# A change to a kernel

A Trainium2 kernel in raw Bass. Each change is traced through the code before it is run; then its result is given, and at the end why.

## The inputs

From the reference program:

~~~python
D_MODEL = 1024
BATCH = 1
SEQ = 512
DEPTH = 2
CTX_LEN = 256
GRID_W = 64
HEAD_DIM = 64
N_HEADS_A = (D_MODEL // 2) // HEAD_DIM
N_KV_A = N_HEADS_A // 4
GQA_GROUP = N_HEADS_A // N_KV_A
WINDOW = 128
BLOCK = 128
BAND = BLOCK + 2 * WINDOW
CONV_CH = D_MODEL // 4
CONV_W = 3
DIFF_DIM = 32
N_HEADS_C = (D_MODEL // 4) // (2 * DIFF_DIM)
N_EXPERTS = 16
EXPERT_FF = D_MODEL
CAPACITY_FACTOR = 2
ROPE_THETA = 10000.0
EPS = 1e-6
NEG_INF = -1e30
A_Q = N_HEADS_A * HEAD_DIM
A_KV = N_KV_A * HEAD_DIM
C_QK = N_HEADS_C * 2 * DIFF_DIM
C_V = N_HEADS_C * 2 * DIFF_DIM
PROJ_SPLITS = (A_Q, A_KV, A_KV, CONV_CH, CONV_CH, CONV_CH, C_QK, C_QK, C_V)
PROJ_DIM = A_Q + 2 * A_KV + 3 * CONV_CH + 2 * C_QK + C_V
MIX_DIM = A_Q + CONV_CH + C_V
kernel_name = 'hybrid_parallel_heads_ec_moe_dit'
_drawn_inputs = setup_inputs
def setup_inputs(seed: int = 0) -> dict:
    key = jax.random.key(seed)
    ks = jax.random.split(key, 20)
    D = D_MODEL
    f32 = jnp.float32
    def nrm(k, shape, s):
        return jax.random.normal(k, shape, f32) * s
    return {
        'x': nrm(ks[0], (BATCH, SEQ, D), 1.0),
        'c': nrm(ks[1], (BATCH, D), 1.0),
        'ctx': nrm(ks[2], (BATCH, CTX_LEN, D), 1.0),
        'c_ctx': nrm(ks[3], (D,), 1.0),
        'w_ada': nrm(ks[4], (DEPTH, D, 6 * D), 0.5 * D ** -0.5),
        'b_ada': nrm(ks[5], (DEPTH, 6 * D), 0.02),
        'norm1': 1.0 + nrm(ks[6], (DEPTH, D), 0.02),
        'norm2': 1.0 + nrm(ks[7], (DEPTH, D), 0.02),
        'w_in': nrm(ks[8], (DEPTH, D, PROJ_DIM), D ** -0.5),
        'w_out': nrm(ks[9], (DEPTH, MIX_DIM, D), MIX_DIM ** -0.5),
        'attn_sink': nrm(ks[10], (DEPTH, N_HEADS_A), 0.5),
        'conv_w': nrm(ks[11], (DEPTH, CONV_W, CONV_CH), CONV_W ** -0.5),
        'diff_lambda': nrm(ks[12], (DEPTH, 4, DIFF_DIM), 0.1),
        'diff_subln': 1.0 + nrm(ks[13], (DEPTH, 2 * DIFF_DIM), 0.02),
        'router': nrm(ks[14], (DEPTH, D, N_EXPERTS), D ** -0.5),
        'w_gate': nrm(ks[15], (DEPTH, N_EXPERTS, D, EXPERT_FF), D ** -0.5),
        'w_up': nrm(ks[16], (DEPTH, N_EXPERTS, D, EXPERT_FF), D ** -0.5),
        'w_down': nrm(ks[17], (DEPTH, N_EXPERTS, EXPERT_FF, D), EXPERT_FF ** -0.5),
        'norm_final': 1.0 + nrm(ks[18], (D,), 0.02),
    }
def setup_inputs(seed=0):
    import zlib
    import numpy as np
    out = dict(_drawn_inputs(seed))
    spreads = {}
    factors = {'norm1': 5.367,
     'norm2': 6.235,
     'attn_sink': 8.0,
     'diff_subln': 190.915,
     'norm_final': 23.819,
     'diff_lambda': 2.739}
    for name, (base, spread) in spreads.items():
        noise = np.random.default_rng([zlib.crc32(name.encode()), seed]).standard_normal(out[name].shape)
        drawn = base * np.exp(spread * noise) if base else spread * noise
        out[name] = __import__('jax').numpy.asarray(drawn.astype(out[name].dtype))
    for name, factor in factors.items():
        out[name] = (out[name] * factor).astype(out[name].dtype)
    return out
~~~

## The kernel

This version passes the check below. Parts that the changes do not touch are left out, as marked.

~~~python
import math
from contextlib import ExitStack
import numpy as np
import concourse.bass as bass
from concourse import mybir
F32 = mybir.dt.float32
F32R = mybir.dt.float32r
BF16 = mybir.dt.bfloat16
U32 = mybir.dt.uint32
# ... lines 10 to 15 stand in the diff
EPS = 1e-6
MASKED = -1e30
RING = 12
SLOT = 2048
HEAD = 64
DIFF = 32
CAPACITY_FACTOR = 2
# ... lines 23 to 25 left out
def rope_tables(seq):
    pos = np.arange(seq)
    parts = []
    for dim in (HEAD, DIFF):
        half = dim // 2
        inv = (np.float32(ROPE_THETA) ** (-np.arange(0, half, 2, dtype=np.float32) / np.float32(half))).astype(np.float32)
        cos, sin = [], []
        for axis in ((pos // GRID_W).astype(np.float32), (pos % GRID_W).astype(np.float32)):
            ang = (axis[:, None] * inv[None, :]).astype(np.float32)
# ... lines 35 to 40 left out
def by_partition(w, rows, cols=None):
# ... lines 42 to 44 left out
    w = w.reshape(*lead, k // (rows * P), rows, P, n // cols, cols)
    w = np.moveaxis(w, -2, -5) if cols < n else w[..., 0, :]
    return np.ascontiguousarray(np.swapaxes(w, -3, -2))
def small_columns(c, c_ctx, norm1, norm2, conv_w, diff_subln, b_ada, attn_sink, diff_lambda):
    rows = [a.reshape(-1, P) for a in (c, c_ctx, norm1, norm2, conv_w, np.tile(diff_subln, (1, 2)), b_ada)]
    flat = [np.broadcast_to(a.reshape(1, -1), (P, a.size)) for a in (attn_sink, diff_lambda)]
    return np.ascontiguousarray(np.concatenate([a.T for a in rows] + flat, 1))
def build_program(nc, x, ctx, w_ada, w_adat, c_rows, w_in, w_out, router, w_gate, w_up, w_down, norm_final, small_in, rope, numbers, out):
    DEPTH, D = w_ada.shape[0], x.shape[2]
# ... lines 54 to 56 left out
    SEQ, CTX = x.shape[1], ctx.shape[1]
    NX, NC = SEQ // P, CTX // P
    NB = NX + NC
    T = NB * P
# ... lines 61 to 64 left out
    CAPX, CAPC = CAPACITY_FACTOR * SEQ // NE, CAPACITY_FACTOR * CTX // NE
    CAP = CAPX + CAPC
    HW = D // (2 * HEAD)
    NKV = HW // 4
    PAIRS = HW // 2
    HD = D // (8 * DIFF)
    NG = 2 * HD
    assert (D, F, KD, NX, NC, NE, HW, HD, PROJ) == (1024, 1024, 8, 4, 2, 16, 8, 4, 2304)
# ... lines 73 to 75 left out
    def sb(name, shape, dt=F32):
        return es.enter_context(nc.sbuf_tensor(name, shape, dt))
    def sem(name):
        return es.enter_context(nc.semaphore(name))
    res = nc.dram_tensor("residual", (T, D), F32, kind="Internal").ap()
    xnd = nc.dram_tensor("normed_rows", (T, D), F32, kind="Internal").ap()
    silu_row = nc.dram_tensor("silu_row", (1, D), F32, kind="Internal").ap()
    ring = sb("ring", [P, RING, SLOT])
    arena_at = nc.sbuf_base
    arena = sb("arena", [P, 25360])
    BIG = 7680
    def area(off, *dims):
        n = int(np.prod(dims))
        ap = arena[:, off:off + n]
        if len(dims) == 2:
            ap = ap.rearrange("p (a b) -> p a b", a=dims[0])
        return ap
    hT = area(0, 8, T)
    convo = area(6144, 2, T)
    products = area(6144, 3 * D // 2).bitcast(BF16).rearrange("p (a k) -> p a k", a=3)
# ... lines 96 to 104 stand in the diff
    PT += [ring[:, 11, 768 * n:768 * n + 768].rearrange("p (a m) -> p a m", a=6) for n in range(2)]
    dout = ring[:, 10, 0:2 * T].rearrange("p (c m) -> p c m", c=2)
    WK = BIG + 14592
    ropet = area(WK, NX, 192)
    rtmp = area(WK + 768, 512)
    rq = [area(WK + 1280 + 512 * n, 512) for n in range(2)]
    kraw = area(WK + 2304, P)
    rk = [area(WK + 2432 + 2 * P * n, 2 * P) for n in range(2)]
    kprod = area(WK + 2944, P)
    PADX, PADC = SEQ + 2, CTX + 2
    upad = area(BIG + 16134, 2, PADX + PADC)
    n_x = [area(BIG + 8448 + D * n, D) for n in range(3)]
    n_n = [area(BIG + 8448 + 3072 + D * n, D) for n in range(2)]
    n_j = area(BIG + 8448 + 5120, D)
    o_x = [area(BIG + D * n, D) for n in range(3)]
    o_n = [area(BIG + 3072 + D * n, D) for n in range(2)]
    o_h = [area(BIG + 5120 + D * n, 8, P) for n in range(2)]
    g1row = [area(BIG + 7168, D), area(BIG + 8192, D)]
    o_t = area(BIG + 9216, D)
    held = [area(8192 + D * t, D) for t in range(NX)]
    h_n = [area(BIG + 9216 - D * n, D) for n in range(2)]
    MOE1 = BIG + 5120
    onehot = area(BIG + 4608, NX * P)
    spare = [area(MOE1 + 1536, D), area(MOE1, D)]
    xg = [area(BIG + 10240, D), area(MOE1 + 1536, D)]
    sg = [area(BIG + 12032, F), area(MOE1 + 2560, 512)]
    hrow = [area(BIG + 13056, F), area(MOE1 + 3072, 512)]
    yg = [area(BIG + 14080, D), area(MOE1 + 3584, 512)]
# ... lines 133 to 139 stand in the diff
    EXTRA = [LATE, [BIG + 10240, BIG + 12288, BIG + 14336] + LATE[0:4]]
    EARLY = [0, 3]
    assert DEPTH == 2
    ident = sb("ident", [P, P])
    identb = sb("identb", [P, P], BF16)
    masks = sb("masks", [P, 2, P], BF16)
    halves = sb("halves", [P, 2])
# ... lines 147 to 161 left out
    lamp = sb("lamp", [P, DEPTH, 2, DIFF])
# ... lines 163 to 166 left out
    smx = sb("smx", [P, 3, 8])
# ... lines 168 to 189 left out
    psum = es.enter_context(nc.psum_tensor("psum", [P, 4096], F32))
    def bank(b, n=512, off=0):
        return psum[:, b * 512 + off:b * 512 + off + n]
    units = []
    where = {}
    def plan(key, srcs):
        where[key] = len(units)
        units.extend(srcs)
    def ada_units(l, g):
        return [(w_ada[l, g, h], 4) for h in range(2)]
    def win_units(l):
        order = [0, 1, 2, 6, 7, 8, 3, 5, 4]
        return [(w_in[l, j], 8) for j in order]
# ... lines 203 to 209 stand in the diff
    assert LONG_CHUNK + LONG_CHUNKS == 4 * GROUPS
    for g in range(HEAD_GROUPS):
        plan(("ada", 0, g), ada_units(0, g))
    for l in range(DEPTH):
        win_all = win_units(l)
        plan(("winA", l), win_all[0:3])
        plan(("winD", l), win_all[3:6])
        for tile in range(3):
            plan(("winC", l, tile), win_all[6 + tile:7 + tile])
        plan(("wout", l), wout_units(l))
# ... lines 220 to 223 left out
    ada_landed = [sem(f"ada_landed{s}") for s in range(ADA_SLOTS)]
# ... lines 225 to 230 left out
    free = sem("ring_free")
# ... lines 232 to 234 left out
    def long_place(l, m):
        turn, u = divmod(m, TURN[l])
        if u < RING:
            n = where[("exp", l)] + u
            return ring[:, n % RING, :], landed[n % RING], 16 * (n // RING + 1 + turn)
        x = u - RING
        at = EXTRA[l][x]
        if l == 0:
            return arena[:, at:at + SLOT], extra_landed[EARLY[1] + x], 16 * (turn + 1)
        loads = len(range(RING + x - EARLY[1], UNITS_E * NE, TURN[0])) if x >= EARLY[1] else 0
        return arena[:, at:at + SLOT], extra_landed[x], 16 * (turn + 1 + loads)
    def spent(n):
        beside = UNITS_E * NE - len(range(where[("exp", 0)], where[("winA", 1)]))
        return n + beside * (n >= where[("winA", 1)])
    def slot(n, k):
        return ring[:, n % RING, :].rearrange("p (k m) -> p k m", k=k)
    def long_slot(l, j):
        return ring[:, (where[("wout", l)] + j) % RING, :].rearrange("p (a k) -> p a k", a=2)
    def c_row(l, s):
        return long_slot(l, LONG_SLOTS)[:, s, :]
    def long_streams(l):
# ... lines 256 to 263 stand in the diff
        e.wait_ge(landed[n % RING], 16 * (n // RING + 1))
    s_const = sem("const_made")
    s_cload = sem("const_loaded")
    s_rout = sem("router_loaded")
    s_lamr = sem("lambdas_loaded")
    s_cs = sem("silu_ready")
# ... lines 270 to 298 left out
    def nq(l):
        return NB if l < DEPTH - 1 else NX
    class Step:
        pass
    def attention(l):
        steps = []
        for kind in "DW":
            for b in range(nq(l)):
                for n in range(HD):
                    st = Step()
                    st.kind, st.b, st.n, st.i = kind, b, n, len(steps)
# ... lines 310 to 316 stand in the diff
                    st.width = st.keys + (kind == "W")
                    st.pair = b * 2 + n // 2 if kind == "D" else 2 * nq(l) + b * 4 + n
                    st.closes = kind == "W" or n % 2 == 1
                    st.pt = [st.i % 4] if kind == "D" else [2 * (st.i % 2), 2 * (st.i % 2) + 1]
                    steps.append(st)
# ... lines 322 to 327 stand in the diff
        return 3584
    SUMS_AT, GAIN_AT = 2, 5
    def gain_chunk(l, st):
        c = st.i - 4 * nq(l) - GAIN_AT
        return divmod(c, 2) if st.kind == "W" and 0 <= c < 2 * nq(l) else None
    def sums_here(l, st):
# ... lines 334 to 357 left out
    def signals(l):
        n = nq(l)
        s = dict.fromkeys("xn rt nt hd ha kvc ta ke vdc tb kde".split(), NB)
        s |= dict.fromkeys("pa pb".split(), NB - 1)
        s |= dict.fromkeys("rope ropeb".split(), NX)
        s |= dict.fromkeys("qe qde x1 ort orc oxn ot od oa lp lc lg".split(), n)
        s |= dict.fromkeys("S nm exp".split(), 16 * n)
        s |= dict.fromkeys("rc scaled T c4".split(), 8 * n)
# ... lines 366 to 370 left out
        s |= dict.fromkeys("asub aexp aff aT pad rows ri".split(), len(list_groups(l)))
# ... lines 372 to 393 left out
    LS = [Layer(l) for l in range(DEPTH)]
    def mixc(k):
        return convo[:, k - 4, :] if k in (4, 5) else hT[:, k, :]
    def toks(b):
        return slice(b * P, (b + 1) * P)
# ... lines 399 to 416 left out
    def conv_done(l, j, part):
# ... lines 418 to 424 left out
        return free, spent(where[("winC", l, j // 2)]) + 1
    def done_o(l, t):
        return LS[l]("po", t + 1) if t < nq(l) - 1 else (free, spent(where[("wout", l)]) + 4)
    GATE0, UP, GATE, DOWN, DOWN_LAST = 0, 4, 8, 12, 8
    PAIR_LOOPS = (NE - 2) // 2
    def unit_no(l, e, m):
        return e * UNITS_E + (spent(where[("exp", l)]) + m)
# ... lines 432 to 445 left out
    def _(sp):
        def load(n):
            if n >= RING:
                sp.wait_ge(free, spent(n) - RING + 1)
            src, k = units[n]
            sp.dma_start(slot(n, k), src).then_inc(landed[n % RING], 16)
        def load_long_ada(l, u):
            if u >= LONG_SLOTS:
                sp.wait_ge(*long_summed(l, u - LONG_SLOTS + 1))
            sp.dma_start(long_slot(l, u % LONG_SLOTS), w_adat[l, u]).then_inc(long_landed[u % LONG_SLOTS], 16)
        n = 0
        sp.dma_start(small[:], small_in[:, 0:SMALL]).then_inc(s_cload, 16)
        for l in range(DEPTH):
            base = where[("exp", l)]
            while n < base:
                if l and n == where[("winA", l)] + 3:
                    sp.wait_ge(*LS[l - 1]("sc", 16 * NE))
                    sp.wait_ge(*LS[l - 1]("sk", 16 * NE))
                    for j in range(3):
                        sp.dma_start(n_x[j], res[toks(j), :]).then_inc(lead_in[j], 16)
                    for j in range(3):
                        sp.wait_ge(*rows_landed(l, j))
                if n == where[("winD", l)]:
                    sp.wait_ge(free, spent(where[("wout", l)] + LONG_SLOTS) - RING + 1)
                    if l == 0:
                        sp.dma_start(long_slot(l, LONG_SLOTS),
                                     c_rows.rearrange("(a s) k -> a s k", a=1).broadcast_to([P, 2, D])).then_inc(s_crow, 16)
                    else:
                        sp.wait_ge(s_crd, 16)
                        sp.dma_start(c_row(l, 0), silu_row.broadcast_to([P, D])).then_inc(s_crow, 16)
                    for u in range(LONG_SLOTS):
                        load_long_ada(l, u)
                if n == where[("wout", l)]:
                    for u in range(LONG_SLOTS, LONG_UNITS):
                        load_long_ada(l, u)
                    sp.wait_ge(*long_summed(l, LONG_UNITS))
# ... lines 482 to 487 stand in the diff
            sp.wait_ge(*LS[l]("AV", 6 * nq(l)))
            sp.wait_ge(*LS[l]("dnorm", 2 * nq(l)))
            def load_long(which, expert, m0):
                for q in range(4):
                    m = m0 + q
                    dst, sem_of, _ = long_place(l, m)
                    if m < RING:
                        sp.wait_ge(free, spent(base) + m + 1 - RING)
                    elif m >= TURN[l]:
                        sp.wait_ge(free, spent(base) + m + 1 - TURN[l])
                    if m == RING + EARLY[l]:
                        sp.wait_ge(free, spent(where[("wout", l)]) + 4)
                        if l < DEPTH - 1:
                            sp.wait_ge(*LS[l]("ot", nq(l)))
                            for j in range(3):
                                sp.wait_ge(*LS[l](f"stx{j}", 16 * len(range(j, nq(l), 3))))
                            for j in range(2):
                                sp.wait_ge(*LS[l](f"stn{j}", 16 * len(range(j, nq(l), 2))))
                    sp.dma_start(dst.rearrange("p (k n) -> p k n", k=2), wv[which][expert, q]).then_inc(sem_of, 16)
# ... lines 507 to 512 left out
            if l < DEPTH - 1:
                n = where[("winA", l + 1)]
        for t in range(NX):
            sp.wait_ge(f_out, t + 1)
            sp.dma_start(out[0, toks(t), :], held[t]).then_inc(s_end, 16)
        sp.wait_ge(s_end, 16 * NX)
    @block.gpsimd
    def _(pool):
# ... lines 521 to 546 left out
        for l in range(DEPTH):
            L = LS[l]
            def rows(b):
                if l == 0:
                    return x[0, toks(b), :] if b < NX else ctx[0, (b - NX) * P:(b - NX + 1) * P, :]
                return res[toks(b), :]
            if l:
                pool.wait_ge(*LS[l - 1]("sc", 16 * NE))
                pool.wait_ge(*LS[l - 1]("sk", 16 * NE))
            for t in range(NB):
                if t >= 3:
                    pool.wait_ge(*L("xn", t - 2))
                if t >= 3 or l == 0:
                    pool.dma_start(n_x[t % 3], rows(t)).then_inc(L[f"nx{t % 3}"], 16)
                if t == 2:
                    pool.dma_start(ropet, rope).then_inc(L["tab"], 16)
            if l == 0:
                pool.wait_ge(s_crs, 1)
# ... lines 565 to 574 stand in the diff
                    u = 2 * st.i
                    p0 = prob[u % NPROB][:, 0:st.keys]
                    pool.tensor_scalar(p0, p0, smx[:, 2, u % 8:u % 8 + 1], None, ALU.mult).then_inc(L["first"], 1)
            tq = nq(l) * P
            pool.wait_ge(*L("mix", 2 * nq(l)))
            pool.tensor_tensor(sqd[:, :, 0:tq], dout[:, :, 0:tq], dout[:, :, 0:tq], ALU.mult).then_inc(L["dsq"], 1)
            pool.wait_ge(*L("AV", 6 * nq(l)))
            for t in range(3):
                pool.dma_start(row_x(l, t), rows(t)).then_inc(L[f"ox{t % 3}"], 16)
            if l == DEPTH - 1:
                pool.wait_ge(*L("ox0", 16))
                pool.dma_start(row_x(l, 3), rows(3)).then_inc(L["ox0"], 16)
            for t in range(nq(l)):
                if l < DEPTH - 1:
                    pool.wait_ge(*L("x1", t + 1))
                    pool.dma_start(res[toks(t), :], o_x[t % 3]).then_inc(L[f"stx{t % 3}"], 16)
                pool.wait_ge(*L("oxn", t + 1))
                pool.dma_start(xnd[toks(t), :], row_n(l, t)).then_inc(L[f"stn{t % 2}"], 16)
                if l < DEPTH - 1 and t + 3 < nq(l):
                    pool.wait_ge(*L(f"stx{t % 3}", 16 * (t // 3 + 1)))
                    pool.dma_start(o_x[t % 3], rows(t + 3)).then_inc(L[f"ox{t % 3}"], 16)
# ... lines 596 to 600 left out
            if l == DEPTH - 1:
# ... lines 602 to 605 left out
                pool.dma_start(modrow[:], numbers.broadcast_to([P, SEQ])).then_inc(s_num, 16)
# ... lines 607 to 610 left out
            def gather():
                pool.indirect_dma_start(out=xg[l][0:n_tok, :], out_offset=None, in_=xnd,
                                        in_offset=bass.IndirectOffsetOnAxis(ap=gidx[0:n_tok, 0:1], axis=0)
                                        ).then_inc(L["gat"], 16)
            if l < DEPTH - 1:
                pool.indirect_dma_start(out=xg[l][0:CAPX, :], out_offset=None, in_=xnd,
                                        in_offset=bass.IndirectOffsetOnAxis(ap=gidx[0:CAPX, 0:1], axis=0)
                                        ).then_inc(L["gl"], 16)
                pool.wait_ge(*L("ri", 2))
                pool.indirect_dma_start(out=xg[l][CAPX:CAP, :], out_offset=None, in_=xnd,
                                        in_offset=bass.IndirectOffsetOnAxis(ap=cidx[:, 0:1], axis=0)
# ... lines 622 to 683 left out
    def _(act):
# ... lines 685 to 691 left out
        act.activation(lam2[:], lam2[:], ACT.Exp).then_inc(s_lam, 1)
        act.wait_ge(s_const, 1)
        for l in range(DEPTH):
            L = LS[l]
            def squared(t):
                act.wait_ge(*rows_landed(l, t))
                alink(act, act.activation(n_j, n_x[t % 3], ACT.Square, accum_out=stat[:, 0, t:t + 1]))
                act.activation(stat[:, 1, t:t + 1], stat[:, 0, t:t + 1], ACT.Sqrt, bias=eps[:], scale=1.0 / D
# ... lines 700 to 702 left out
            for i in range(NB + 2):
                if i < NB:
# ... lines 705 to 707 left out
                    for k in range(4, 8):
                        ins = act.activation(hT[:, k, toks(t)], bank(1, P, (k - 4) * P), ACT.Identity,
                                             bias=mod[:, l, k, s:s + 1], scale=acol[:, l, 0, k, s:s + 1])
# ... lines 711 to 716 left out
                if 1 <= i <= NB:
# ... lines 718 to 722 left out
                    if t < NX:
                        if t >= 1:
                            act.wait_ge(*L("rope", t))
                        act.activation(kraw, bank(kb, P), ACT.Copy)
                    else:
                        act.activation(rk[t % 2].rearrange("p (g two d) -> p g two d", g=NKV, two=2),
                                       bank(kb, P).rearrange("p (g d) -> p g d", g=NKV).unsqueeze(2)
                                       .broadcast_to([P, NKV, 2, HEAD]), ACT.Copy)
                        if l < DEPTH - 1:
                            act.activation(rq[t % 2], bank(2 + t % 2), ACT.Copy)
                    act.activation(v_sb[:, t, :], bank(kb, P, P), ACT.Copy).then_inc(L["kvc"], 1)
                if i >= 2:
                    t = i - 2
                    if t < nq(l):
                        act.wait_ge(*L("ta", t + 1))
                        act.activation(qT[:, :, toks(t)], bank(6).rearrange("p (a m) -> p a m", a=4), ACT.Copy,
                                       scale=HEAD ** -0.5).then_inc(L["qe"], 1)
            for i in range(NB + 1):
                if i < NB:
                    t = i
                    act.wait_ge(*done_b(l, t))
                    act.activation(vd_sb[:, t, :], bank(4 + t % 2, 256), ACT.Copy)
                    if t >= NX:
                        act.wait_ge(*L("tb", t - 1))
                        q0 = 0 if l < DEPTH - 1 else 256
                        act.activation(rq[t % 2][:, q0:512], bank(2 + t % 2, 512 - q0, q0), ACT.Copy)
                    act_last = act.activation(stat[:, 0, t:t + 1], eps[:], ACT.Copy)
                    act_last.then_inc(L["vdc"], 1)
# ... lines 751 to 758 stand in the diff
            def exponent(st, x):
                u = 2 * st.i + x
# ... lines 761 to 768 stand in the diff
                j, part, ks = conv_piece(l, i - 1)
                if ends(ks) and j < 2:
                    act.wait_ge(*conv_done(l, j, part))
                    at, n = (1, SEQ) if part == "main" else (PADX + 1, CTX)
                    act.activation(upad[:, j, at:at + n], bank(6, n), ACT.Copy).then_inc(L["ce"], 1)
                if i < len(steps):
                    exponent(steps[i], 0)
                    exponent(steps[i], 1)
                if i >= 2:
                    st = steps[i - 2]
                    act.wait_ge(*L("T", st.i + 1))
                    if reader_before(l, st.i):
                        act.wait_ge(*L("AV", reader_before(l, st.i)))
                    for x, buf in enumerate(st.pt):
                        at, n = turned_at(st, x), len(st.blocks)
                        ins = act.activation(PT[buf][:, 0:n, :],
                                             psum[:, at:at + n * P].rearrange("p (a m) -> p a m", a=n), ACT.Copy)
# ... lines 786 to 790 left out
            for t in range(nq(l)):
# ... lines 792 to 797 left out
                act.activation(stat[:, 1, t:t + 1], stat[:, 0, t:t + 1], ACT.Sqrt, bias=eps[:], scale=1.0 / D
                               ).then_inc(L["ort"], 1)
                act.wait_ge(*L("orc", t + 1))
                act.activation(row_n(l, t), row_x(l, t), ACT.Copy, scale=stat[:, 2, t:t + 1]).then_inc(L["oxn"], 1)
                if t == NX:
                    act.wait_ge(*L("asub", 1))
                    act.activation(aff[:, 0:NX, :], aff[:, 0:NX, :], ACT.Exp).then_inc(L["aexp"], 1)
# ... lines 805 to 807 left out
                for k in range(4, 8):
                    ins = act.activation(o_h[t % 2][:, k, :], bank(5, P, (k - 4) * P), ACT.Identity,
                                         bias=mod[:, l, 24 + k, s:s + 1], scale=acol[:, l, 1, k, s:s + 1])
# ... lines 811 to 814 left out
                act.activation(lgpart[t % 2], bank(7, P, P * (t % 2)), ACT.Copy).then_inc(L["lc"], 1)
            b0, b1 = list_groups(l)[-1][0:2]
            act.wait_ge(*L("asub", len(list_groups(l))))
            act.activation(aff[:, b0:b1, :], aff[:, b0:b1, :], ACT.Exp).then_inc(L["aexp"], 1)
# ... lines 819 to 822 left out
            act.activation(g2row[l][:, 0:n_col], psum[:, 0:n_col], ACT.Copy).then_inc(L["g2e"], 1)
            n_col = 512 if l == DEPTH - 1 else 768
            def silu(e, units_done):
                act.wait_ge(free, units_done)
                act.activation(sg[l][:, 0:n_col], psum[:, 1024:1024 + n_col], ACT.Silu).then_inc(L["silu"], 1)
# ... lines 828 to 832 left out
        for t in range(NX):
            act.wait_ge(f_sum, t + 1)
            alink(act, act.activation(spare[t % 2], held[t], ACT.Square, accum_out=stat[:, 0, t:t + 1]))
            act.activation(stat[:, 1, t:t + 1], stat[:, 0, t:t + 1], ACT.Sqrt, bias=eps[:], scale=1.0 / D
                           ).then_inc(f_rms, 1)
    @block.tensor
    def _(pe):
        mm, tr = pe.matmul, pe.transpose
        pe.wait_ge(s_const, 1)
        pe.wait_ge(s_cs, 1)
        def ada_mm(gi, at=0):
            l, g = ada_order[gi]
            if gi:
                pe.wait_ge(s_row, gi)
            for h in range(2):
                m = 2 * (gi - 4) + h
                if gi < 4:
                    n = where[("ada", l, g)] + h
                    arrive(pe, n)
                else:
                    n = ADA_SLOT + m % ADA_SLOTS
                    pe.wait_ge(ada_landed[m % ADA_SLOTS], 16 * (m // ADA_SLOTS + 1))
                for j in range(4):
                    ins = mm(psum[32 * j:32 * j + 32, at:at + 512], cs[:, 4 * h + j, :], slot(n, 4)[:, j, :], start=h == 0,
                             stop=h == 1)
                ins.then_inc(free if gi < 4 else ada_free, 1)
        def ada_tr(gi, b=1):
            pe.wait_ge(s_row, gi + 1)
            if gi:
                pe.wait_ge(s_col, gi)
# ... lines 863 to 865 left out
        def turn_block(l, t):
            pe.wait_ge(*LS[l]("xn", t + 1))
            for k in range(KD):
                ins = tr(bank(k // 4, P, (k % 4) * P), n_n[t % 2][:, k * P:(k + 1) * P], ident[:])
            ins.then_inc(LS[l]["nt"], 1)
# ... lines 871 to 875 left out
        for l in range(DEPTH):
            L = LS[l]
            last = l == DEPTH - 1
            for i in range(NB + 2):
# ... lines 880 to 886 left out
                if 1 <= i <= NB:
# ... lines 888 to 893 left out
                    for j in range(3):
                        if last and t >= NX and j < 2:
                            continue
                        if t == 0:
                            arrive(pe, where[("winA", l)] + j)
                        dst = bank(2 + t % 2, 256, 256 * j) if j < 2 else bank(4 + t % 2, 256)
                        for k in range(KD):
                            ins = mm(dst, hT[:, k, toks(t)], slot(where[("winA", l)] + j, 8)[:, k, :], start=k == 0,
                                     stop=k == KD - 1)
                        if t == (NX if last and j < 2 else NB) - 1:
                            ins.then_inc(free, 1)
# ... lines 905 to 920 left out
            for i in range(NB + 1):
                if i < NB:
# ... lines 923 to 928 left out
                    for j in range(3):
# ... lines 930 to 936 left out
                        if t == 0:
                            arrive(pe, where[("winD", l)] + j)
                        dst = bank(2 + t % 2, 256, 256 * j) if j < 2 else bank(4 + t % 2, 256)
                        for k in range(KD):
                            ins = mm(dst, hT[:, k, toks(t)], slot(where[("winD", l)] + j, 8)[:, k, :], start=k == 0,
                                     stop=k == KD - 1)
                        if t == (NX if last and j < 1 else NB) - 1:
                            ins.then_inc(free, 1)
                        elif j == 2:
                            ins.then_inc(L["pb"], 1)
                if i >= 1:
# ... lines 948 to 955 left out
                    else:
                        pe.wait_ge(*L("kde", t))
                        pe.wait_ge(*L("qde", min(t, nq(l))))
                    for a in range(0 if t < nq(l) else 2, 4):
                        ins = tr(bank(6 + a // 2, P, (a % 2) * P), rq[t % 2][:, a * P:(a + 1) * P], ident[:])
                    ins.then_inc(L["tb"], 1)
            steps = ATT[l]
# ... lines 963 to 992 stand in the diff
                        mm(psum[:, s0 + 512:s0 + 640], identb[:], masks[:, 1, :], start=False, stop=True)
                    elif near and st.b == 0:
                        mm(psum[:, s0 + 384:s0 + 512], identb[:], masks[:, 1, :], start=False, stop=True)
                    elif near:
                        mm(psum[:, s0 + 256:s0 + 384], identb[:], masks[:, 0, :], start=False, stop=True)
                    h = 2 * st.n + x
                    mm(psum[:, s0 + st.keys:s0 + st.keys + 1], ident[:], sinkb[:, l, h:h + 1], start=True, stop=True
                       ).then_inc(L["S"], 1)
            def beside(i):
                j, part, ks = conv_piece(l, i)
                if part:
# ... lines 1004 to 1006 left out
                    if cc == 0 and part == "main" and ks[0] == 0:
                        arrive(pe, where[("winC", l, tile)])
                    t0, n = (0, SEQ) if part == "main" else (SEQ, CTX)
                    for k in ks:
                        ins = mm(bank(6, n), slot(where[("winC", l, tile)], 8)[:, k, cc * P:(cc + 1) * P],
                                 hT[:, k, t0:t0 + n], start=k == 0, stop=k == KD - 1)
                    if ends(ks):
                        if cc and part == ("main" if last else "ctx"):
                            ins.then_inc(free, 1)
                        else:
                            ins.then_inc(L["cm" if part == "main" else "cx"], 1)
            def turn(st):
# ... lines 1019 to 1021 left out
                if st.kind == "W" and steps[st.i - 1].kind == "D":
                    pe.wait_ge(*L("ce", conv_results(l, 99)))
                for x in range(len(st.pt)):
                    at = turned_at(st, x)
                    for m in range(len(st.blocks)):
                        ins = tr(psum[:, at + m * P:at + (m + 1) * P], prob[(2 * st.i + x) % NPROB][:, m * P:(m + 1) * P],
                                 ident[:])
                ins.then_inc(L["T"], 1)
            def values(st):
# ... lines 1031 to 1034 left out
                if sums_here(l, st):
                    pe.wait_ge(*L("dsq", 1))
                    for t in range(nq(l)):
                        for cc in range(2):
                            mm(psum[:, a0 + 256 + 4 * t + 2 * cc:a0 + 256 + 4 * t + 2 * cc + 2], sqd[:, cc, toks(t)],
                               halves[:], start=True, stop=True)
                if gain_chunk(l, st):
                    t, cc = gain_chunk(l, st)
                    pe.wait_ge(*L("dsr", 1))
                    for h in range(2):
                        mm(psum[64 * h:64 * h + 64, a0 + P:a0 + 2 * P],
                           dms[:, 2, t, cc, h:h + 1].broadcast_to([P, HEAD]), ident[:], start=True, stop=True)
                bufs = st.pt if st.kind == "W" else steps[st.i - 1].pt + st.pt
                for n, kb in enumerate(st.blocks):
# ... lines 1049 to 1056 left out
            pe.wait_ge(*L("kde", NB))
            pe.wait_ge(*L("qde", nq(l)))
# ... lines 1059 to 1093 left out
            def mixed_rows(t, ks):
                for k in ks:
# ... lines 1096 to 1100 left out
                    if t == nq(l) - 1 and k % 2 == 1:
                        ins.then_inc(free, 1)
# ... lines 1103 to 1125 left out
            def logits(t):
# ... lines 1127 to 1129 left out
                mm(bank(6, NE, t * NE), lgpart[t % 2], sel[:], start=True, stop=True).then_inc(L["lg"], 1)
            def turn_lists(g):
                rows = list_groups(l)[g][2][-1] + NE
# ... lines 1133 to 1136 left out
            def slots_across(g):
# ... lines 1138 to 1142 left out
                ins.then_inc(L["rows"], 1)
# ... lines 1144 to 1170 left out
            def turn_rows(e):
                pe.wait_ge(*L("gat", e * 16 + 16))
                rows, step = (CAPX, CAPX) if last else (CAP, P)
# ... lines 1174 to 1176 left out
            def product(e, m0, b, lhs, lhs_c, between=None):
                for q in range(4):
# ... lines 1179 to 1198 left out
                    ins.then_inc(free, 1)
# ... lines 1200 to 1212 left out
            def part_of_first(m0, b, latents, at_last=None):
                for q in range(4):
# ... lines 1215 to 1229 left out
                    if not latents:
                        ins.then_inc(free, 1)
# ... lines 1232 to 1236 left out
            if last:
                mm(bank(0, NE), ident[:], sel[:], start=True, stop=True).then_inc(L["sa"], 1)
# ... lines 1239 to 1255 left out
            def to_tokens(e, part):
# ... lines 1257 to 1259 left out
                for blk in (2 * part, 2 * part + 1):
                    for h in range(2):
                        half = slice(64 * h, 64 * h + 64)
# ... lines 1263 to 1289 left out
    def _(dve):
# ... lines 1291 to 1306 left out
        dve.tensor_reduce(lam2[:].rearrange("p l j -> p (l j)"), lamp[:].rearrange("p l j d -> p (l j) d"),
                          axis=AX_X, op=ALU.add).then_inc(s_lamx, 1)
# ... lines 1309 to 1311 left out
        def ada_row(gi, b=0):
# ... lines 1313 to 1315 left out
            if gi < 4:
                dve.wait_ge(free, where[("ada", l, g)] + 2)
# ... lines 1318 to 1367 left out
        def swap_sin(src, n, dim, tab, tmp):
            h = dim // 4
            S = tab[:, dim:2 * dim]
# ... lines 1371 to 1377 left out
        for l in range(DEPTH):
# ... lines 1379 to 1382 left out
            for i in range(NB + 2):
                if i < NB:
                    t, s = i, stream(i)
                    dve.wait_ge(*L("nt", t + 1))
                    for k in range(4):
                        ins = ts(hT[:, k, toks(t)], bank(0, P, k * P), acol[:, l, 0, k, s:s + 1], mod[:, l, k, s:s + 1],
# ... lines 1389 to 1392 left out
                if 1 <= i <= NB and i - 1 < NX:
# ... lines 1394 to 1399 left out
                    tab = ropet[:, t, 0:2 * HEAD]
                    C = swap_sin(bank(2 + t % 2), HW, HEAD, tab, rtmp)
                    dlink(dve, tt(rq[t % 2].rearrange("p (h d) -> p h d", d=HEAD),
                                  bank(2 + t % 2).rearrange("p (h d) -> p h d", d=HEAD),
                                  C.unsqueeze(1).broadcast_to([P, HW, HEAD]), ALU.mult))
                    dlink(dve, tt(rq[t % 2], rq[t % 2], rtmp, ALU.add))
                    dve.wait_ge(*L("kvc", t + 1))
                    swap_sin(kraw, NKV, HEAD, tab, rtmp[:, 0:P])
                    k_in = kraw.rearrange("p (g d) -> p g d", d=HEAD)
                    k_out = kprod.rearrange("p (g d) -> p g d", d=HEAD)
                    dlink(dve, tt(k_out, k_in, C.unsqueeze(1).broadcast_to([P, NKV, HEAD]), ALU.mult))
                    twice = [P, NKV, 2, HEAD]
                    tt(rk[t % 2].rearrange("p (g two d) -> p g two d", g=NKV, two=2),
                       k_out.unsqueeze(2).broadcast_to(twice),
                       rtmp[:, 0:P].rearrange("p (g d) -> p g d", d=HEAD).unsqueeze(2).broadcast_to(twice), ALU.add
                       ).then_inc(L["rope"], 1)
                long_sums(l, sum(LONG_A[l][:i]), LONG_A[l][i])
                if i >= 2:
                    t = i - 2
                    dve.wait_ge(*L("ta", t + 1))
                    dve.tensor_copy(kTd[:, :, toks(t)], bank(7, 256).rearrange("p (g m) -> p g m", g=NKV)
                                    ).then_inc(L["ke"], 1)
            for i in range(NB + 1):
# ... lines 1423 to 1425 left out
                if i < NX:
# ... lines 1427 to 1432 left out
                    dve.wait_ge(*(L("ropeb", t) if t else L("rope", NX)))
                    C = swap_sin(bank(2 + t % 2), 16, DIFF, ropet[:, t, 2 * HEAD:], rtmp)
                    dlink(dve, tt(rq[t % 2].rearrange("p (g d) -> p g d", d=DIFF),
                                  bank(2 + t % 2).rearrange("p (g d) -> p g d", d=DIFF),
                                  C.unsqueeze(1).broadcast_to([P, 16, DIFF]), ALU.mult))
                    tt(rq[t % 2], rq[t % 2], rtmp, ALU.add).then_inc(L["ropeb"], 1)
# ... lines 1439 to 1446 stand in the diff
            steps = ATT[l]
# ... lines 1448 to 1455 stand in the diff
            def mixed(st):
                dve.wait_ge(*L("AV", st.pair + 1))
                a0 = values_at(st)
                if sums_here(l, st):
                    dve.tensor_copy(dms[:, 0, 0:nq(l)].rearrange("p t c h -> p (t c h)"),
                                    psum[:, a0 + 256:a0 + 256 + 4 * nq(l)]).then_inc(L["dss"], 1)
                if gain_chunk(l, st):
                    t, cc = gain_chunk(l, st)
                    stt(hT[:, 6 + cc, toks(t)], dout[:, cc, toks(t)], sublc[:, l:l + 1], psum[:, a0 + P:a0 + 2 * P],
                        ALU.mult, ALU.mult).then_inc(L["dnorm"], 1)
                dve.tensor_copy((dout[:, st.n // 2, :] if st.kind == "D" else mixc(st.n))[:, toks(st.b)],
                                psum[:, a0:a0 + P]).then_inc(L["mix"], 1)
            def strips(part):
                return [(0, 0, SEQ)] * (part == "main") + [(SEQ, PADX, CTX)] * (part == "ctx")
# ... lines 1470 to 1489 left out
            for i in range(len(steps) + 4):
# ... lines 1491 to 1493 left out
                if i >= 4 and steps[i - 4].kind == "W":
# ... lines 1495 to 1498 left out
                if 1 <= i <= len(steps):
# ... lines 1500 to 1503 left out
                    dve.reciprocal(smx[:, 2, u:u + 2], smx[:, 1, u:u + 2]).then_inc(L["rc"], 1)
                    dve.wait_ge(*L("rc", st.i + 1))
                    if st.kind == "D":
                        r = smx[:, 2, u + 1:u + 2]
                        tt(r, r, nlam[:, l:l + 1], ALU.mult).then_inc(L["rl"], 1)
                    else:
                        ts(p0, p0, smx[:, 2, u:u + 1], None, ALU.mult)
                        ts(p1, p1, smx[:, 2, u + 1:u + 2], None, ALU.mult).then_inc(L["scaled"], 1)
# ... lines 1512 to 1514 left out
                if 1 <= i <= len(steps) and steps[i - 1].kind == "D":
# ... lines 1516 to 1520 left out
                    stt(p0, p1, smx[:, 2, u + 1:u + 2], p0, ALU.mult, ALU.add).then_inc(L["scaled"], 1)
# ... lines 1522 to 1545 left out
            def list_rows(g):
                rows = list_groups(l)[g][2]
                return slice(rows[0], rows[-1] + NE)
            def lists_in(g):
                rows = list_rows(g)
# ... lines 1551 to 1559 left out
            def best_eight(g, r):
                rows = list_rows(g)
# ... lines 1562 to 1581 left out
            def latents_merged():
                dve.wait_ge(*L("rows", 1))
# ... lines 1584 to 1592 left out
            def context_placed():
                dve.wait_ge(*L("rows", 2))
                ts(cidx[:], ctx_i[0:CAPC, 0:1], float(SEQ), None, ALU.add)
                ts(iT[CAPX:CAP, :], ctx_i[CAPX:CAP, :], float(SEQ), None, ALU.add).then_inc(L["ri"], 1)
# ... lines 1597 to 1659 left out
            def gated(e, units_done):
                if last and isinstance(e, int) and e == 0:
                    dve.wait_ge(*L("stn1", 16 * len(range(1, nq(l), 2))))
                dve.wait_ge(free, units_done)
                dve.wait_ge(*L("silu", e + 1))
                tt(hrow[l][:, 0:n_col], psum[:, 2048:2048 + n_col], sg[l][:, 0:n_col], ALU.mult).then_inc(L["he"], 1)
# ... lines 1666 to 1669 left out
            def rows_out(e, units_done):
# ... lines 1671 to 1681 left out
                dve.wait_ge(free, units_done)
# ... lines 1683 to 1690 left out
            def summed(e, part):
                dve.wait_ge(*L("sa", e * 2 + (part + 2)))
                for blk in (2 * part, 2 * part + 1):
                    for h in range(2):
                        half = held[blk][:, 512 * h:512 * h + 512]
# ... lines 1696 to 1744 left out
        def final_sum(t):
            e = NE - 1
            if t % 2 == 0:
                dve.wait_ge(*LS[-1]("sa", 2 * e + t // 2 + 2))
            for h in range(2):
                half = held[t][:, 512 * h:512 * h + 512]
# ... lines 1751 to 1753 left out
        dve.wait_ge(*LS[-1]("ad", 2 * (NE - 1)))
# ... lines 1755 to 1794 left out
~~~

## The check

Each version is built for the chip and then run in the instruction-level simulator with its race detector on. The run must end, and the outputs must be finite and agree with the reference within bounds. A version can fail by a data race, a semaphore race, a deadlock, NaN or inf, wrong values, a read of memory that it has not written, or a refusal by the build. The simulator fills memory that was never written with NaN and refuses most reads of bytes that still belong to an earlier tile.

## Change 1, to the kernel above

~~~diff
--- before.py
+++ after.py
@@ -10,6 +10,7 @@
 ALU = mybir.AluOpType
 ACT = mybir.ActivationFunctionType
 AX_X = mybir.AxisListType.X
+AX_XY = mybir.AxisListType.XY
 P = 128
 GRID_W = 64
 ROPE_THETA = 10000.0
@@ -96,9 +97,10 @@
     qT = area(BIG, 4, T)
     kTd = area(BIG + 3072, 2, T)
     v_sb = area(BIG + 4608, NB, P)
-    qdT = area(BIG + 5376, 2, T)
+    qd = [area(BIG + 5376, 2, T), ring[:, 9, 0:2 * T].rearrange("p (c m) -> p c m", c=2)]
     vd_sb = area(BIG + 6912, NB, 256)
-    kd = area(BIG + 8448, 2, T)
+    kd = area(BIG + 8448, 4, T // 2)
+    KEY_HALVES = [(0, 1, 4), (2, 3, 5)]
     NPROB = 6
     prob = [area(BIG + 9984 + 769 * n, 769) for n in range(NPROB)]
     PT = [area(BIG + 14598, 6, P), area(BIG + 15366, 6, P)]
@@ -133,7 +135,7 @@
     work = [area(BIG + 16128, 2 * P), area(MOE1 + 4096, 2 * P)]
     g2row = [area(BIG + 16640, D), area(MOE1 + 4352, 512)]
     fgain = area(BIG + 16384, D)
-    sqd = kd
+    sqd = area(BIG + 8448, 2, T)
     xs = [[area(BIG + 5120 + 8 * CAP * n, 8, CAP) for n in range(2)], [area(MOE1 + 8 * CAPX * n, 8, CAPX) for n in range(2)]]
     hTs = [area(BIG + 5120 + 16 * CAP, 6, P), area(MOE1 + 16 * CAPX, 4, P)]
     LATE = [SLOT * n for n in range(6)]
@@ -203,7 +205,7 @@
     def wout_units(l):
         return [(w_out[l, h], 2) for h in range(4)]
     ADA_REST = [(l, g) for l in range(1, DEPTH) for g in range(HEAD_GROUPS)]
-    ADA_SLOT, ADA_SLOTS = 8, 2
+    ADA_SLOT, ADA_STRIDE, ADA_SLOTS = 8, 2, 2
     LONG_UNITS, LONG_SLOTS = w_adat.shape[1], 2
     LONG_CHUNK = 4 * HEAD_GROUPS
     LONG_CHUNKS = 2 * LONG_UNITS
@@ -256,8 +258,8 @@
         return 2 if l < DEPTH - 1 else 1
     def long_summed(l, units):
         return long_sum, sum(LONG_CHUNKS * long_streams(j) for j in range(l)) + 2 * units * long_streams(l)
-    LONG_A = [(0, 0, 3, 3, 3, 4, 6, 6), (0, 0, 2, 2, 2, 2, 4, 4)]
-    LONG_D = [(5, 5, 5, 5, 6, 6, 7), (2, 2, 2, 2, 3, 3, 2)]
+    LONG_A = [(0, 0, 3, 4, 4, 5, 8, 7), (0, 2, 2, 3, 3, 3, 4, 4)]
+    LONG_D = [(7, 7, 7, 6, 6, 0, 0), (3, 3, 3, 2, 0, 0, 0)]
     for l in range(DEPTH):
         assert sum(LONG_A[l]) + sum(LONG_D[l]) == LONG_CHUNKS * long_streams(l)
     def arrive(e, n):
@@ -310,7 +312,7 @@
                     if b >= NX:
                         st.blocks = list(range(NX, NB))
                     elif kind == "D":
-                        st.blocks = list(range(NB))
+                        st.blocks = [j for half in KEY_HALVES for j in half]
                     else:
                         st.blocks = list(range(NX, NB)) + [j for j in (b - 1, b, b + 1) if 0 <= j < NX]
                     st.keys = P * len(st.blocks)
@@ -322,6 +324,16 @@
         return steps
     def scores_at(st, x):
         return 1024 * x
+    def half_keys(st):
+        return st.keys // 2
+    def scored(st, x):
+        s0 = scores_at(st, x)
+        if st.kind == "W":
+            return psum[:, s0:s0 + st.width]
+        return psum[:, s0:s0 + 1024].rearrange("p (h k) -> p h k", h=2)[:, :, 0:half_keys(st)]
+    def key_place(t):
+        h = int(t in KEY_HALVES[1])
+        return h, P * KEY_HALVES[h].index(t)
     def turned_at(st, x):
         return 2048 + x * st.keys
     def values_at(st):
@@ -482,6 +494,8 @@
                     if l == 0:
                         sp.wait_ge(s_crd, 16)
                         sp.wait_ge(ada_free, len(ada_stream))
+                if l == DEPTH - 1 and n == where[("wout", l)] + 3:
+                    sp.wait_ge(*LS[l]("S", 8 * nq(l)))
                 load(n)
                 n += 1
             wv = [w[l] for w in (w_gate, w_up, w_down)]
@@ -565,10 +579,10 @@
                 pool.dma_start(silu_row, c_row(0, 0)[0:1, :]).then_inc(s_crd, 16)
                 for m, (src, k) in enumerate(ada_stream):
                     if m < ADA_SLOTS:
-                        pool.wait_ge(free, ADA_SLOT + m + 1)
+                        pool.wait_ge(free, ADA_SLOT + ADA_STRIDE * m + 1)
                     else:
                         pool.wait_ge(ada_free, m - ADA_SLOTS + 1)
-                    pool.dma_start(slot(ADA_SLOT + m % ADA_SLOTS, k), src).then_inc(ada_landed[m % ADA_SLOTS], 16)
+                    pool.dma_start(slot(ADA_SLOT + ADA_STRIDE * (m % ADA_SLOTS), k), src).then_inc(ada_landed[m % ADA_SLOTS], 16)
             for st in ATT[l]:
                 if st.kind == "D":
                     pool.wait_ge(*L("rc", st.i + 1))
@@ -751,8 +765,11 @@
                 if i >= 1 and i - 1 < nq(l):
                     t = i - 1
                     act.wait_ge(*L("tb", t + 1))
-                    act.activation(qdT[:, :, toks(t)], bank(6, 256).rearrange("p (a m) -> p a m", a=2), ACT.Copy,
-                                   scale=DIFF ** -0.5).then_inc(L["qde"], 1)
+                    for r in range(0, P, HEAD):
+                        for x in range(2):
+                            ins = act.activation(qd[x][r:r + HEAD, :, toks(t)], psum[HEAD * x:HEAD * x + HEAD, 3072:3328]
+                                                 .rearrange("p (a m) -> p a m", a=2), ACT.Copy, scale=DIFF ** -0.5)
+                    ins.then_inc(L["qde"], 1)
             act.wait_ge(*L("ropeb", NX))
             act.wait_ge(*L("tb", NB))
             steps = ATT[l]
@@ -761,8 +778,10 @@
                 act.wait_ge(*L("nm", u + 1))
                 if x == 0 and st.i >= 3:
                     act.wait_ge(*L("T", st.i - 2))
-                s0 = scores_at(st, x)
-                act.activation(prob[u % NPROB][:, 0:st.width], psum[:, s0:s0 + st.width], ACT.Exp,
+                p = prob[u % NPROB][:, 0:st.width]
+                if st.kind == "D":
+                    p = p.rearrange("p (h k) -> p h k", h=2)
+                act.activation(p, scored(st, x), ACT.Exp,
                                bias=smx[:, 0, u % 8:u % 8 + 1], accum_out=smx[:, 1, u % 8:u % 8 + 1]
                                ).then_inc(L["exp"], 1)
             for i in range(len(steps) + 2):
@@ -963,30 +982,31 @@
             def scores(st):
                 if st.i:
                     pe.wait_ge(*L("exp", 2 * st.i))
-                near = st.blocks[NC:] if st.kind == "W" else []
+                if st.kind == "D":
+                    k0, n = key_place(st.blocks[0])[1], half_keys(st)
+                    for h in range(2):
+                        for x in range(2):
+                            rows = slice(64 * h + 32 * x, 64 * h + 32 * x + 32)
+                            s0 = scores_at(st, x) + 512 * h
+                            ins = mm(psum[:, s0:s0 + n], qd[st.n % 2][rows, st.n // 2, toks(st.b)],
+                                     kd[rows, st.n, k0:k0 + n], start=True, stop=True)
+                            if h:
+                                ins.then_inc(L["S"], 1)
+                    return
+                near = st.blocks[NC:]
                 t0 = near[0] * P if near else 0
-                if st.kind == "D":
-                    pieces = [(0, CTX, SEQ)] if st.b >= NX else [(0, SEQ, 0), (SEQ, CTX, SEQ)]
-                else:
-                    pieces = [(0, CTX, SEQ)]
-                    if near:
-                        pieces += [(256, 256, t0)]
-                    if len(near) == 3:
-                        pieces += [(512, P, t0 + 256)]
+                pieces = [(0, CTX, SEQ)]
+                if near:
+                    pieces += [(256, 256, t0)]
+                if len(near) == 3:
+                    pieces += [(512, P, t0 + 256)]
                 for at, n, k0 in pieces:
                     for x in range(2):
                         s0 = scores_at(st, x) + at
-                        if st.kind == "D":
-                            g = 2 * st.n + x
-                            rows, c = slice(32 * (g % 4), 32 * (g % 4) + 32), g // 4
-                            q, key = qdT[rows, c, toks(st.b)], kd[rows, c, k0:k0 + n]
-                        else:
-                            rows = slice(64 * x, 64 * x + 64)
-                            q, key = qT[rows, st.n, toks(st.b)], kTd[rows, st.n // 2, k0:k0 + n]
-                        ins = mm(psum[:, s0:s0 + n], q, key, start=True, stop=st.kind == "D" or at == 0)
-                        if st.kind == "D" and at == pieces[-1][0]:
-                            ins.then_inc(L["S"], 1)
-                for x in range(2 if st.kind == "W" else 0):
+                        rows = slice(64 * x, 64 * x + 64)
+                        mm(psum[:, s0:s0 + n], qT[rows, st.n, toks(st.b)], kTd[rows, st.n // 2, k0:k0 + n], start=True,
+                           stop=at == 0)
+                for x in range(2):
                     s0 = scores_at(st, x)
                     if len(near) == 3:
                         mm(psum[:, s0 + 256:s0 + 384], identb[:], masks[:, 0, :], start=False, stop=True)
@@ -1439,8 +1459,12 @@
                 if i >= 1:
                     t = i - 1
                     dve.wait_ge(*L("tb", t + 1))
-                    dve.tensor_copy(kd[:, :, toks(t)], bank(7, 256).rearrange("p (a m) -> p a m", a=2)
-                                    ).then_inc(L["kde"], 1)
+                    h, at = key_place(t)
+                    heads = kd[HEAD * h:HEAD * h + HEAD, :, at:at + P].rearrange("p (a x) m -> p x a m", x=2)
+                    for x in range(2):
+                        ins = dve.tensor_copy(heads[:, x], psum[HEAD * x:HEAD * x + HEAD, 3584:3840]
+                                              .rearrange("p (a m) -> p a m", a=2))
+                    ins.then_inc(L["kde"], 1)
                 long_sums(l, sum(LONG_A[l]) + sum(LONG_D[l][:i]), LONG_D[l][i])
             for col in (0, PADX - 1, PADX, PADX + PADC - 1):
                 ins = dve.memset(upad[:, :, col:col + 1], 0.0)
@@ -1448,8 +1472,7 @@
             def maximum(st, x):
                 u = 2 * st.i + x
                 dve.wait_ge(*L("S", u + 1))
-                s0 = scores_at(st, x)
-                dve.tensor_reduce(smx[:, 0, u % 8:u % 8 + 1], psum[:, s0:s0 + st.width], axis=AX_X, op=ALU.max,
+                dve.tensor_reduce(smx[:, 0, u % 8:u % 8 + 1], scored(st, x), axis=AX_X if st.kind == "W" else AX_XY, op=ALU.max,
                                   negate=True).then_inc(L["nm"], 1)
             def weights(st):
                 return [prob[(2 * st.i + x) % NPROB][:, 0:st.keys] for x in range(2)]
~~~

### Trace

1. The diff in order.
- `AX_XY` is a new constant.
- `qdT` becomes `qd[0]` (arena) and `qd[1]` (ring slot 9, words 0:1536). `kd` is reshaped to 4 x 384, and `KEY_HALVES` is new.
- `sqd` gets its own view at BIG + 8448.
- `ADA_STRIDE` = 2 is added beside `ADA_SLOT, ADA_SLOTS` = 8, 2.
- `LONG_A` and `LONG_D` are redistributed.
- D steps take their blocks in half order. `half_keys`, `scored` and `key_place` are new.
- SP waits on `S` before unit wout+3 of the last layer.
- Pool loads the ada stream into slots 8 and 10.
- ACT makes four copies per block into `qd`. The exponent, PE scores, DVE `kd` copies and maximum follow the new layout.

2. Unit numbers. `ada_mm` takes its head units for `gi < 4`, two per group, so ada holds units 0..7. Then layer 0 has winA 8,9,10, winD 11,12,13, winC 14,15,16, wout 17..20 and exp from 21. Their slots are 8,9,10 / 11,0,1 / 2,3,4 / 5,6,7,8 / 9 onwards. The new SP wait at wout+3 of layer 1 fits a layout in which that unit falls in slot 9; the planning of exp is in left-out lines.

3. Key layout. For token block t, `key_place` gives 0→(0,0), 1→(0,128), 4→(0,256), 2→(1,0), 3→(1,128), 5→(1,256). `kd` partitions 64h.. receive `heads[:, x]`, whose index is 2a + x. The old mapping put g = 2n + x at rows 32(g%4), column g//4, so head n sits on source partitions 64(n%2).. and a = n//2. That equals index 2a + x. `qd[x]` copies source partitions 64x to both halves, and the scores read `qd[st.n % 2][rows, st.n // 2]` with rows 64h + 32x. Heads match.

4. Score banks. x = 0 writes banks 0 and 1 for h = 0 and 1, and x = 1 writes banks 2 and 3. With n = 384 each output stays in one bank, and the row tiles 0, 32, 64, 96 each have their own bank. The Trainium skill's PSUM page names row tiles sharing a bank as the danger; none share. For a context step, blocks are [4, 5], k0 = 256, n = 128: half 0 supplies block 4 and half 1 block 5, in the order of `st.blocks`. `prob` is viewed as 2 x 384 or 2 x 128, so probabilities remain contiguous for `turn`, and `values` iterates `st.blocks`. `S` rises twice per step, at h = 1 with x = 0 then x = 1. Both h outputs of x = 0 precede its increment. This closes.

5. Sums. `LONG_A[0]` = 31 and `LONG_D[0]` = 33, total 64; the old split was 25 + 39 = 64. Layer 1 has 21 + 11 = 32, as the old 16 + 16. Does earlier consumption block SP? SP reaches the long loads after winA, and later units after winC, whose ring waits are on earlier units. No cycle shows.

6. The `S` wait. Layer 1 has nq = 4, and D has 16 steps with 32 increments; `8 * nq(l)` = 32. After it no score reads `qd[1]`. Nothing in D scores needs wout+3. In layer 0 the next ring load of slot 9 is exp, after `AV` 6nq. Both overwrites of `qd[1]` are ordered.

7. `qd[1]` against unit 9. ACT writes it after `tb`, which PE increments after its winA matmuls; the Trainium skill's TensorE page says matmuls start and complete in program order. The old weights in slot 9 are no longer wanted by winA at that point. `kd` and `sqd` overlap, but Pool waits for `mix` 2nq, behind all D scores.

8. The ada stream, producer side. Pool: `dma_start(slot(ADA_SLOT + ADA_STRIDE * (m % ADA_SLOTS), k), src)` with `ada_landed[m % ADA_SLOTS]`. m = 0 goes to slot 8 after free ≥ 9, m = 1 to slot 10 after free ≥ 11, m = 2 to 8, m = 7 to 10. Slot 10 also holds `dout`; can a load or read of it meet `dout`? Pool issues the whole stream before its first attention multiply, and the scores occupy banks 0 to 3. That question depends partly on where `ada_mm` is called, which is left out.

9. The consumer side. `ada_mm` for gi ≥ 4 is printed: `n = ADA_SLOT + m % ADA_SLOTS`, `pe.wait_ge(ada_landed[m % ADA_SLOTS], ...)`, then `slot(n, 4)[:, j, :]`. No hunk alters it. For gi = 4: h = 0 gives m = 0, n = 8, correct. h = 1 gives m = 1, n = 9. The bytes that landed are in slot 10. PE reads slot 9 for m = 1, 3, 5, 7, in full: j = 0..3 covers words 0:2048. Nothing reads the data in slot 10.

10. What slot 9 holds then. It is unit 9, a slab of `w_in`, until ACT writes `qd[1]` over words 0:1536. Both are written and finite, so no unwritten read follows. The h = 1 half of each layer 1 modulation product therefore uses foreign numbers on every schedule.

11. Is that read ordered with the ACT writes? ACT writes `qd[1][..., toks(t)]` after `tb` ≥ t + 1, words 128t and 768 + 128t. PE waits `qde` t only just before the transposes of block t in the printed branch. In loop trip i, between the `tb` increment of block i − 2 and the next transposes, ACT writes block i − 2 of `qd[1]` with no PE wait on it. An `ada_mm` in the projection part of trip 2 or later reads slot 9 whole in that gap. For i = 3, ACT writes words 128:256 while PE may read 0:512. The `vdc` count at that point does not cover that write either, as `vdc` for t precedes `qde` of t − 1 on ACT.

12. Do the calls sit there? The call lines are left out. The stream begins only after winA is freed at the last block of the first loop (free ≥ 9 and 11), runs through two slots for eight loads with `ada_free` handshakes and `s_row` waits, and banks 0 to 3 are needed by attention afterwards. The D projection loop is the natural home, overlapping the `qd` writes. If all calls were ahead of the first `tb`, only the wrong numbers would remain.

13. Weighing. The mismatch of slot 9 and slot 10 is certain. Wrong values follow on every schedule, but the run's race detector meets PE reads against ACT writes of slot 9 first if any late `ada_mm` falls in the D loop, which the pacing makes likely. The forecast is a data race on ring slot 9, with wrong values as the alternative.

Verdict before the run: it fails with a data race (chance of passing: 3 in 100).

### Result

The version failed with a data race.

~~~text
RaceCondition: Single-core race (core 0)
READ(ring) without proper synchronization with prior op WRITE(ring) which is Activation instruction #67, but this READ is only synchronized with Activation instructions through #63.
Prior Instruction I-1448 : ACT Activation out=[dt.float32@ring_set+18432:[[24576, 64], [768, 2], [1, 128]]] in=[dt.float32@psum_set+265216:[[4096, 64], [1, 256]], 0, 0.1767766952966369, 0] func=ActivationFunctionType.Copy 
Current Instruction I-3003 :  PE Matmult wait:S[ada_landed1]>=32 out=[dt.float32@psum_set:[[4096, 32], [1, 512]]] in=[dt.float32@ring_set+18432:[[24576, 128], [1, 512]], dt.float32@cs_set+128:[[256, 128], [1, 32]]] start_tensor_calc=False stop_tensor_calc=True tile_size=(128, 32) tile_position=(0, 0) 
~~~

## Trying a fix

Steps 9 and 11 found it. `ring_set+18432` is slot 9 (9 × 2048); `ada_landed1>=32` is m = 3. Activation #67 writes block 0 of `qd[1]`; the matmul knows only #63. `ada_mm` must read slot 10, where Pool loads odd m.

~~~diff
--- before.py
+++ after.py
@@ -870,5 +870,5 @@
                     arrive(pe, n)
                 else:
-                    n = ADA_SLOT + m % ADA_SLOTS
+                    n = ADA_SLOT + ADA_STRIDE * (m % ADA_SLOTS)
                     pe.wait_ge(ada_landed[m % ADA_SLOTS], 16 * (m // ADA_SLOTS + 1))
                 for j in range(4):
~~~

Consumer and producer now name the same slots, 8 and 10, under the same `ada_landed` counts, so slot 9 is left to `qd[1]` and odd m gets its own weights. The new risk is slot 10 against `dout`: `mixed` writes it after `AV`, which likely follows every `ada_mm` in PE order. The key layout, score banks and chunk sums agree on recount; the left-out calls and the planning of layer 1 remain the main doubt. Chance of passing: 88 in 100.

The patched version passed the check.

The patched version passed the check, which confirms that the reader formula was the fault; it was not run on a chip. The patch cures it, adds no wait and gives up nothing of the change. The forecast's doubt about slot 10 and `dout`, partly resting on left-out call lines, brought no report. The remaining hunks passed together, and none was tested alone. The printed lines show no other stale reader.

## Why change 1 failed

A read needs a wait, or a chain of waits, that covers another engine's earlier write of its bytes; the message and the code give this rule. A landing semaphore vouches for the bytes that its load wrote, not for another engine's write that no chain of waits puts before that load. Before the change, Pool and PE used the same formula and slot 9 held no `qd[1]`. A chip would be harmed: by the code, odd m multiplies bytes that are not the ada weights in any order (values not run).

The trace in hindsight. The forecast of a data race on slot 9 was right. Steps 9 and 11 decided it, and they hold: step 9 set the untouched reader formula against Pool's new stride, and step 11 named the pair of accesses. Step 12 guessed the placement of the left-out `ada_mm` calls, and step 13's ranking leaned on it; the result settles that at least one such read lacks order with an ACT write. The foreign weights in the h = 1 half share this cause and are absent from the patched version.

To carry over. When a change re-strides where a DMA stream lands, recompute the slot in every consumer for each remainder of the index, and check what now occupies the slot that a stale formula would still read.
